# One transformer layer: pooling, differential attention, product-key expert feed-forward

A Trainium2 kernel in raw Bass, and a series of changes to it. Each change is traced through the code, then its result is given.

The kernel runs one layer over 512 tokens in four blocks of 128, with matmuls on pe, float32r high and low splits on act and dve or pool, and order made by explicit semaphores and drains. In the expert part, 20 and then 3 × 36 tiles of `downT` pass through `draw`, `dhi` and `dlo` to pe, and act stores their GELU to `ged`. In the same three passes dve routes one dense block per pass, and 16 batches of one-hot products build the gate matrix `gmat`. The fourth block is handled by rows: pool gathers expert rows into `d_ring` with indirect DMAs, and dve dots each row with `h2row` into a column of `pre_s`. `d_in` tells dve that a row has landed, and `dot_done` tells pool that a slot is free.

## The inputs

The reference program's inputs, by name, type and shape:

~~~text
x: float32 [1, 512, 1024]
c: float32 [1, 1024]
positions: int32 [1, 512]
norm_mix_gain: float32 [1, 1024]
norm_ffn_gain: float32 [1, 1024]
w_ada: float32 [1, 1024, 6144]
b_ada: float32 [1, 6144]
w_in: float32 [1, 1024, 4096]
w_gate: float32 [1, 1024, 2048]
b_gate: float32 [1, 2048]
pool_w: float32 [1, 4, 256, 256]
pool_scale: float32 [1, 1024]
lambda_q1: float32 [1, 64]
lambda_k1: float32 [1, 64]
lambda_q2: float32 [1, 64]
lambda_k2: float32 [1, 64]
attn_subln_gain: float32 [1, 1024]
w_branch_pool: float32 [1, 1024, 1024]
w_branch_attn: float32 [1, 1024, 1024]
w_out: float32 [1, 1024, 1024]
peer_w_query: float32 [1, 1024, 2048]
peer_sub_keys: float32 [1, 2, 128, 128]
peer_down: float32 [1, 16384, 1024]
peer_up: float32 [1, 16384, 1024]
final_norm_gain: float32 [1024]
~~~

## The kernel

This version passes the check below. Parts that the changes do not touch are left out, as marked.

~~~python
import concourse.bass as bass
from concourse import mybir
from contextlib import ExitStack
import numpy as np
P = 128
D = 1024
S = 512
KT = D // P
TB = S // P
CH = 256
HEADS = 8
HD = 64
ROT = 16
WINDOWS = (2, 4, 8, 16)
PADW = 16
NKEYS = 128
PH = 8
TOPK = 16
EPS = 1e-6
LAM_INIT = 0.8 - 0.6 * float(np.exp(-0.3 * 0))
DTB = 3
DT = DTB * P
ET = 128
UN = 16
BT = 8
GC = 16
GG = 8
DN0 = 20
DNA = 16
DNB = 20
DN = DNA + DNB
DR = 3
EXP_AT = 11
DROWS = 5
ROWS = 45
NEG = -3.0e38
MASKED = -1.0e30
MAGIC = 12582912.0
TWO_PI = (6.28125, 0.0019350051879882812, 3.0199157663446332e-07)
PI_BELOW = 3.1415925
C_ID, C_ROT, C_MASK, C_FREQ, C_INV, C_IOTA = 0, 128, 256, 384, 385, 401
C_W = 401 + 128
K_C, K_BADA, K_BGATE, K_PSCALE, K_GMIX, K_GFFN, K_SUBLN = 0, 8, 56, 72, 80, 88, 96
K_W = 104
STAGES = (("xp", 4), ("gateA", 4), ("pool", 1), ("branchP", 4), ("gateB", 4), ("q", 4), ("k", 4),
          ("v", 4), ("branchA", 4), ("out", 4), ("query", 8))
def chunk_plan():
    return [(s, c) for s, n in STAGES for c in range(n)]
CHUNKS = chunk_plan()
FIRST = {s: CHUNKS.index((s, 0)) for s, _ in STAGES}
def stream_plan():
    order = [("ada", j, r) for j in range(2) for r in range(4)]
    late = [("ada", j, r) for j in range(2, 6) for r in range(4)]
    for n in range(len(CHUNKS)):
        order.append(("w", n))
        if n >= FIRST["pool"] - 3 and late:
            order.append(late.pop(0))
    return order
STREAM = stream_plan()
AT = {item: n for n, item in enumerate(STREAM)}
RAW_SLOTS = 3
def after_batch(b):
    first = DNA + b + b // 4
    return [first] + ([first + 1] if b % 4 == 3 else [])
def rows_of_batch(b):
    return list(range(3 * b - 3, 3 * b)) if b else []
def tile_plan():
    tiles = []
    for s, c in CHUNKS:
        if s == "pool":
            tiles += [(s, n, "dve") for n in range(8)]
        elif s == "v":
            tiles += [(s, c * TB + tb, "act") for tb in range(TB)]
        else:
            who = "dve" if s in ("branchP", "branchA", "out") else "act"
            tiles += [(s, 2 * c + n, who) for n in range(2)]
    tiles += [("score", n, "act") for n in range(16)]
    tiles += [("h2tok", n, "dve") for n in range(2)]
    tiles += [("x1tok", n, "act") for n in range(8)]
    tiles += [("gaterow", n, "dve") for n in range(2)]
    return tiles
TILES = tile_plan()
TILE_AT = {(k, i): n for n, (k, i, _) in enumerate(TILES)}
def emptied(kind, index):
    n = TILE_AT[kind, index]
    who = TILES[n][2]
    return who, sum(1 for t in TILES[:n + 1] if t[2] == who)
def layer(nc, consts, chans, rows, xT_d, pos_d, subk_d, ada_d, wdram, downT, down, up, gmat, ged, x1d, gated, out):
    f32, f32r = mybir.dt.float32, mybir.dt.float32r
    i32, u32 = mybir.dt.int32, mybir.dt.uint32
    ALU, ACT, AX = mybir.AluOpType, mybir.ActivationFunctionType, mybir.AxisListType
    with ExitStack() as ctx:
        def sem(name):
            return ctx.enter_context(nc.semaphore(name))
        region = ctx.enter_context(nc.sbuf_tensor("region_base", [P, 1], f32))
        base = 64
        taken = [0]
        def place(name, shape, dt, kb):
            lead = int(kb * 1024) - base
            with ExitStack() as tmp:
                if lead > 0:
                    tmp.enter_context(nc.sbuf_tensor(name + "_lead", [P, lead // 4], f32))
                t = tmp.enter_context(nc.sbuf_tensor(name, shape, dt))
            return t
        low = [0.25]
        def small(name, shape, dt=f32):
            words = int(np.prod(shape[1:]))
            t = place(name, shape, dt, low[0])
            low[0] += ((words * 4 + 63) // 64) * 64 / 1024
            assert low[0] <= 12, low[0]
            return t
# ... lines 112 to 172 left out
        q2T = place("q2T", [P, 2 * PH, S], f32, 68)
        s_all = place("s_all", [P, TB, 2 * PH, NKEYS], f32, 12)
        oh_eq = place("oh_eq", [P, 2, 2, BT, P], f32r, 60)
        gstage = place("gstage", [P, 2, ET, GC], f32, 44)
        ohI_hi = place("ohI_hi", [P, 2, BT, P], f32r, 76)
        ohI_lo = place("ohI_lo", [P, 2, BT, P], f32r, 84)
        s_cur = place("s_cur", [P, 2 * PH, NKEYS], f32, 132)
        s_left = place("s_left", [P, 2 * PH, NKEYS], f32, 140)
        cand_left = place("cand_left", [P, PH, TOPK * TOPK], f32, 140)
        onehot = place("onehot", [P, PH, TOPK, TOPK], f32, 140)
        dot_junk = place("dot_junk", [P, D], f32, 140)
        cand = place("cand", [P, PH, TOPK, TOPK], f32, 148)
        draw = place("draw", [P, DR, D], f32, 156)
        dhi = place("dhi", [P, DR, KT, P], f32r, 168)
        dlo = [place(f"dlo{n}", [P, KT, P], f32r, kb) for n, kb in enumerate((92, 96, 185))]
        d_ring = [place(f"d_ring{n}", [P, D], f32, kb) for n, kb in enumerate((36, 40, 144, 148, 152))]
        x1stage = place("x1stage", [P, TB, D], f32, 164)
        uraw = place("uraw", [P, 4, D], f32, 20)
        uhi = place("uhi", [P, 4, D], f32r, 44)
        ulo = place("ulo", [P, 4, D], f32r, 60)
        gein = place("gein", [P, 4, DT], f32, 76)
        wf = place("wf", [P, 2, DT], f32, 82)
        w_hi = place("w_hi", [P, 4, DT], f32r, 85)
        w_lo = place("w_lo", [P, 4, DT], f32r, 91)
        gtile = place("gtile", [P, 2, DT // GC, GG * GC], f32, 100)
# ... lines 198 to 204 left out
        def scratch(name, shape, dt=f32):
            t = place(name, shape, dt, at[0])
            at[0] += ((int(np.prod(shape[1:])) * 4 + 63) // 64) * 64 / 1024
            assert at[0] <= 207, at
            return t
        h2row = scratch("h2row", [P, D])
        gate_row = scratch("gate_row", [P, D])
        idx3 = scratch("idx3", [P, P + UN], i32)
        assert 3 * ROWS <= P + UN
        share3 = scratch("share3", [P, P])
        picked = scratch("picked", [P, 3, P])
# ... lines 216 to 242 left out
        bank = ctx.enter_context(nc.psum_tensor("bank", [P, 8, S], f32))
# ... lines 244 to 283 left out
        pads = sem("pads")
        x1_stored = sem("x1_stored")
        cur_ready = sem("cur_ready")
        logit_ready = sem("logit_ready")
        exp_done = sem("exp_done")
        picked_ready = sem("picked_ready")
        pickT_ready = sem("pickT_ready")
        pickTs_ready = sem("pickTs_ready")
        gTlo_ready = sem("gTlo_ready")
        oh_ready = sem("oh_ready")
        gmm = sem("gmm")
        gbank_free = sem("gbank_free")
        g_stored = [sem(f"g_stored{n}") for n in range(2)]
        idx_ready = sem("idx_ready")
        draw_in = [sem(f"draw_in{n}") for n in range(DR)]
        uraw_in = [sem(f"uraw_in{n}") for n in range(4)]
        dhi_ready = sem("dhi_ready")
        dlo_ready = sem("dlo_ready")
        pre_done = sem("pre_done")
# ... lines 303 to 310 left out
        wf_ready = sem("wf_ready")
        whi_ready = sem("whi_ready")
        wlo_ready = sem("wlo_ready")
        zeros_ready = sem("zeros_ready")
        psum_done = sem("psum_done")
        idxd_ready = sem("idxd_ready")
        idxc_ready = sem("idxc_ready")
        pool_step = sem("pool_step")
        dve_step = sem("dve_step")
        d_in = [sem(f"d_in{n}") for n in range(DROWS)]
        u_in = [sem(f"u_in{n}") for n in range(8)]
        dot_done = sem("dot_done")
        sum_done = sem("sum_done")
        pre3_ready = sem("pre3_ready")
        gel3_ready = sem("gel3_ready")
        rows_free = sem("rows_free")
        x1b_in = sem("x1b_in")
        y_ready = sem("y_ready")
        ss_ready = sem("ss_ready")
# ... lines 330 to 332 left out
        def wait_emptied(eng, kind, index):
            who, n = emptied(kind, index)
            eng.wait_ge(act_emptied if who == "act" else dve_emptied, n)
        def raw_arrived(eng, n):
            eng.wait_ge(raw_in[n % RAW_SLOTS], 16 * (n // RAW_SLOTS + 1))
        def raw_w(n):
            return raw[:, AT["w", n] % RAW_SLOTS, :].rearrange("p (k n) -> p k n", k=KT)
        N_OP = dict(norm1=0, pooled=8, ya=16, o=24, merged=32, norm2=40)
        N_MEAN = dict(norm1=0, o=1, norm2=1 + HEADS)
        UNITS = [(h, qb) for h in range(HEADS) for qb in range(TB)]
        @block.sync
        def _(sp):
            sp.dma_start(cst[:, :], consts).then_inc(const_in, 16)
            sp.dma_start(chan[:, :], chans).then_inc(const_in, 16)
            sp.dma_start(xT[:, :, :], xT_d).then_inc(xT_in, 16)
            for n, item in enumerate(STREAM):
                if n >= RAW_SLOTS:
                    sp.wait_ge(raw_free, n - RAW_SLOTS + 1)
# ... lines 351 to 369 left out
            def load_down(i, j):
                sp.wait_ge(dlo_ready, i + 1)
                sp.dma_start(draw[:, (j + 1) % DR, :], downT[bass.ds(i, 1)].rearrange("a p n -> (a p) n"))\
                  .then_inc(draw_in[(j + 1) % DR], 16)
            for i in range(DN0):
                load_down(i, i)
            with sp.Fori(0, DTB) as tb:
                for j in range(DN):
                    load_down(tb * DN + DN0 + j, DN0 + j)
# ... lines 379 to 381 left out
                sp.dma_start(draw[:, slot, :], downT[n]).then_inc(draw_in[slot], 16)
            def load_up(i, slot):
                sp.wait_ge(ulo_ready, i + 1)
                sp.dma_start(uraw[:, slot, :], up[bass.ds(i * P, P), :]).then_inc(uraw_in[slot], 16)
            for n in range(2):
                sp.wait_ge(ge_stored[n], 16 * ET // 2)
                sp.wait_ge(g_stored[n], 16 + 16 * DT // GC // 2)
            sp.wait_ge(gmm, 2 + DTB * P // BT)
            sp.wait_ge(pre_done, ET)
            sp.dma_start(gain_row[:, :], rows[:, 0:D]).then_inc(x1b_in, 16)
            with sp.Fori(0, ET // UN) as it:
                for e in range(UN):
                    if e % GG == 0:
                        half = e // GG
                        sp.wait_ge(g_free, 2 * it + half + 1)
                        sp.dma_start(gtile[:, half],
                                     gmat[:, :, bass.ds(it * UN + e, GG), :]
                                     .rearrange("c p i t -> p c (i t)")).then_inc(g_in[half], 16)
                    sp.wait_ge(wf_ready, it * UN + e + 1)
                    sp.dma_start(gein[:, e % 4, :],
                                 ged[bass.ds(it * UN + e, 1)].rearrange("a p n -> (a p) n"))\
                      .then_inc(ge_in[e % 4], 16)
                    load_up(it * UN + e, e % 4)
# ... lines 405 to 416 left out
        def _(pe):
            def mm3(dst, lhi, llo, rhi, rlo, first, last):
                pe.matmul(dst, lhi, rhi, start=first, stop=False)
                pe.matmul(dst, lhi, rlo, start=False, stop=False)
                return pe.matmul(dst, llo, rhi, start=False, stop=last)
            def free_bank(t):
                if t >= 4:
                    wait_emptied(pe, *TILES[t - 4][:2])
            def mean(rhs, b=6):
                for k in range(len(rhs)):
                    last = pe.matmul(bank[:, b, :], ones[:, :], rhs[k], start=(k == 0),
                                     stop=(k == len(rhs) - 1))
                last.then_inc(mean_ready, 1)
            def ada_columns(j):
                pe.wait_ge(ada_acc, j + 1)
                if j:
                    pe.wait_ge(ada_done, j)
                for m in range(KT):
                    last = pe.matmul(bank[:, 7, m:m + 1], acc_ada[:, j % 2, m * P:(m + 1) * P],
                                     ones[:, 0:1], start=True, stop=True)
                last.then_inc(ada_col, 1)
            def rotate(n):
                pe.wait_ge(act_emptied, emptied("q", 0)[1] + n)
                if n >= 2:
                    pe.wait_ge(rot_used, n - 1)
                pe.matmul(bank[:, 4 + n % 2, :], rotm, q_raw[:, n % 2, :], start=True, stop=True)\
                  .then_inc(rot_ready, 1)
# ... lines 444 to 454 left out
                def scores(u):
                    h, qb = UNITS[u]
                    par, n = u % 2, (qb + 1) * P
                    if u >= 2:
                        pe.wait_ge(prob_ready, 2 * (u - 1))
                    else:
                        wait_emptied(pe, "v", 4 * TB - 1)
                    for c in range(2):
                        last = pe.matmul(bank[:, 2 * par + c, 0:n],
                                         qT[c * HD:(c + 1) * HD, h, qb * P:(qb + 1) * P],
                                         kT[c * HD:(c + 1) * HD, h, 0:n], start=True, stop=True)
                    last.then_inc(sc_ready, 1)
                def values(u):
                    h, qb = UNITS[u]
                    pe.wait_ge(trs_ready, u + 1)
                    if qb == 0 and h >= 2:
                        pe.wait_ge(o_ready, h - 1)
                    for kb in range(qb + 1):
                        last = pe.matmul(bank[:, 6 + h % 2, qb * P:(qb + 1) * P],
                                         v_t[:, kb, h * P:(h + 1) * P],
                                         combT[:, u % 2, kb * P:(kb + 1) * P],
                                         start=(kb == 0), stop=(kb == qb))
                    last.then_inc(pv_ready, 1)
# ... lines 478 to 496 left out
            def norm2_mean():
                pe.wait_ge(x1sq_ready, 1)
                mean([sq2[:, 0, :]])
# ... lines 500 to 577 left out
            wait_emptied(pe, "gaterow", 1)
            pe.sem_inc(gmm, 2)
            def down_products(i, j):
                pe.wait_ge(ge_ready, i + 1)
                pe.wait_ge(dlo_ready, i + DR + 1)
                slot = (j + 1) % DR
                for k in range(KT):
                    last = mm3(bank[:, 6 + j % 2, 0:DT], dhi[:, slot, k, :], dlo[slot][:, k, :],
                               r1_hi[:, k, 0:DT], r1_lo[:, k, 0:DT], k == 0, k == KT - 1)
                last.then_inc(pre_done, 1)
            for i in range(DN0):
                down_products(i, i)
            with pe.Fori(0, DTB) as tb:
                for j in range(DNA):
                    down_products(tb * DN + DN0 + j, DN0 + j)
                pe.wait_ge(picked_ready, tb + 1)
                for n in range(3):
                    last = pe.transpose(bank[:, 4, n * P:(n + 1) * P], picked[:, n, :], ident)
                last.then_inc(pickT_ready, 1)
                for b in range(P // BT):
                    par = b % 2
                    pe.wait_ge(oh_ready, tb * (P // BT) + b + 1)
                    pe.wait_ge(gbank_free, tb * (P // BT) + b + 1)
                    for n in range(BT):
                        dst = bank[:, 2 * par + n // 4, (n % 4) * P:(n % 4 + 1) * P]
                        pe.matmul(dst, oh_eq[:, par, 1, n, :], ohI_hi[:, par, n, :], start=True, stop=False)
                        last = pe.matmul(dst, oh_eq[:, par, 1, n, :], ohI_lo[:, par, n, :],
                                         start=False, stop=True)
                    last.then_inc(gmm, 1)
                    for j in after_batch(b):
                        down_products(tb * DN + DN0 + j, DN0 + j)
            pe.wait_ge(gbank_free, 2 + DTB * P // BT)
            pe.wait_ge(zeros_ready, 1)
            for b in range(2 * DTB):
                pe.matmul(bank[:, b, :], zeros[:, 0:P], zeros[:, :], start=True, stop=False)
            pe.sem_inc(up_done, 2)
            with pe.Fori(0, ET // UN) as it:
                for e in range(UN):
                    i, slot = it * UN + e, e % 4
                    pe.wait_ge(wlo_ready, i + 1)
                    pe.wait_ge(ulo_ready, i + 5)
                    for tb in range(DTB):
                        lh, ll = (x[:, slot, tb * P:(tb + 1) * P] for x in (w_hi, w_lo))
                        for half in range(2):
                            rh, rl = (x[:, slot, half * S:(half + 1) * S] for x in (uhi, ulo))
                            last = mm3(bank[:, 2 * tb + half, :], lh, ll, rh, rl, False, False)
                    last.then_inc(up_done, 1)
            for b in range(2 * DTB):
                last = pe.matmul(bank[:, b, :], zeros[:, 0:P], zeros[:, :], start=False, stop=True)
            last.then_inc(psum_done, 1)
        def w_done(eng, n):
            stage, c = CHUNKS[n]
            last = {"pool": 7, "v": c * TB + TB - 1}.get(stage, 2 * c + 1)
            eng.wait_ge(tile_ready, TILE_AT[stage, last] + 1)
        @block.scalar
        def _(act):
            def whi_make(n):
                if n >= len(CHUNKS):
                    return
                raw_arrived(act, AT["w", n])
                if n >= 2:
                    w_done(act, n - 2)
                act.activation(whi[:, n % 2], raw_w(n), ACT.Copy).then_inc(hi_ready, 1)
            def tile(kind, i):
                t = TILE_AT[kind, i]
                act.wait_ge(tile_ready, t + 1)
                return bank[:, t % 4, :]
            def root(n, scale, b=6, dst=rms1[:, :], ahead=0):
                act.wait_ge(mean_ready, n + 1)
                if n > ahead:
                    act.wait_ge(root_used, n - ahead)
                act.activation(dst, bank[:, b, :], ACT.Sqrt, bias=eps_t[:, :], scale=scale)\
                   .then_inc(root_ready, 1)
# ... lines 651 to 668 left out
            def attention():
                def exps(u):
                    h, qb = UNITS[u]
                    par, n = u % 2, (qb + 1) * P
                    act.wait_ge(max_ready, u + 1)
                    if u >= 2:
                        act.wait_ge(comb_ready, u - 1)
                    for c in range(2):
                        act.activation(prob[:, par, c, 0:n], bank[:, 2 * par + c, 0:n], ACT.Exp,
                                       bias=att_bias[:, par, c:c + 1], scale=HD ** -0.5,
                                       accum_out=att_sum[:, par, c:c + 1]).then_inc(prob_ready, 1)
                exps(0)
                exps(1)
                for u, (h, qb) in enumerate(UNITS):
# ... lines 683 to 685 left out
                    act.activation(combT[:, u % 2, 0:(qb + 1) * P], bank[:, 4 + u % 2, 0:(qb + 1) * P],
                                   ACT.Copy).then_inc(trs_ready, 1)
                    if qb == 0 and h:
                        act.wait_ge(pv_ready, u)
# ... lines 690 to 704 left out
            def split_o(h):
                act.wait_ge(part_ready, 16 + h + 1)
                act.activation(r1_hi[:, h, :], tmpo[:, h, :], ACT.Copy).then_inc(ahi_ready, 1)
            for n, (stage, c) in enumerate(CHUNKS):
                whi_make(n + 1)
# ... lines 710 to 728 left out
                elif stage == "pool":
                    for i in range(8):
                        src = tile(stage, i)
                        act.activation(ya_hi[:, i, :], src, ACT.Identity, bias=0.0,
                                       scale=chan[:, K_PSCALE + i:K_PSCALE + i + 1]).then_inc(ahi_ready, 1)
                elif stage in ("q", "k"):
                    for m in range(2):
                        i = 2 * c + m + (HEADS if stage == "k" else 0)
                        src = tile(stage, 2 * c + m)
                        if i >= 2:
                            act.wait_ge(rot_used, i - 1)
                        act.activation(q_raw[:, i % 2, :], src, ACT.Copy).then_inc(act_emptied, 1)
                elif stage == "v":
                    for tb in range(TB):
                        act.activation(v_t[:, tb, c * CH:(c + 1) * CH], tile(stage, c * TB + tb)[:, 0:CH],
                                       ACT.Copy).then_inc(act_emptied, 1)
                elif stage == "branchA":
                    for m in range(2):
                        i = 2 * c + m
                        act.wait_ge(part_ready, 24 + i + 1)
                        act.activation(hT_hi[:, i, :], tmpo[:, i, :], ACT.Copy).then_inc(ahi_ready, 1)
                elif stage == "out":
                    if c == 3:
# ... lines 752 to 760 left out
            for n in range(16):
                tb, g = n // 4, n % 4
                act.activation(s_all[:, tb, 4 * g:4 * g + 4, :].rearrange("p a b -> p (a b)"),
                               tile("score", n), ACT.Copy).then_inc(act_emptied, 1)
            for n in range(8):
                act.activation(x1stage[:, n // 2, (n % 2) * S:(n % 2 + 1) * S], tile("x1tok", n), ACT.Copy)\
                   .then_inc(act_emptied, 1)
            act.sem_inc(gbank_free, 2)
            wait_emptied(act, "gaterow", 1)
            def stage_scores(src):
                act.activation(s_cur[:, :, :].rearrange("p a b -> p (a b)"), src, ACT.Copy)\
                   .then_inc(cur_ready, 1)
            def exponentials(n):
                act.wait_ge(logit_ready, n + 1)
                act.activation(expo[:, :, :], logit[:, :, :], ACT.Exp).then_inc(exp_done, 1)
            for n in range(2):
                act.sem_inc(g_stored[n], 16)
            act.sem_inc(ge_ready, 2)
            def down_hi(j, tb=None):
                slot, use = (j + 1) % DR, (j + DR) // DR if (j + 1) % DR else (j + 1) // DR
                act.wait_ge(draw_in[slot], 16 * use if tb is None else tb * (16 * DN // DR) + 16 * use)
                act.activation(dhi[:, slot].rearrange("p a b -> p (a b)"), draw[:, slot, :], ACT.Copy)\
                   .then_inc(dhi_ready, 1)
            def down_tile(i, j, tb=None):
                act.wait_ge(pre_done, i + 1)
                if j >= 2:
                    act.wait_ge(ge_stored[j % 2], 16 * (j // 2) if tb is None
                                else tb * (16 * DN // 2) + 16 * (j // 2))
                act.activation(ge[:, j % 2, :], bank[:, 6 + j % 2, 0:DT], ACT.Gelu)\
                   .then_inc(ge_ready, 1)
                down_hi(j + DR, tb)
                act.drain()
                act.dma_start(ged[bass.ds(i, 1)].rearrange("a p n -> (a p) n"), ge[:, j % 2, :])\
                   .then_inc(ge_stored[j % 2], 16)
            act.drain()
            for j in range(DR):
                down_hi(j)
            stage_scores(s_all[:, DTB].rearrange("p a b -> p (a b)"))
            for j in range(DN0):
                if j == EXP_AT:
                    exponentials(0)
                down_tile(j, j)
            with act.Fori(0, DTB) as tb:
                stage_scores(s_all[:, bass.ds(tb, 1)].rearrange("p c a b -> p (c a b)"))
                for j in range(DNA):
                    if j == EXP_AT:
                        exponentials(tb + 1)
                    down_tile(tb * DN + DN0 + j, DN0 + j, tb)
                act.wait_ge(pickT_ready, tb + 1)
                act.activation(ijT[:, :, :].rearrange("p a b -> p (a b)"), bank[:, 4, 0:2 * P], ACT.Copy)
                act.activation(gT_hi[:, :], bank[:, 4, 2 * P:3 * P], ACT.Copy).then_inc(pickTs_ready, 1)
                for b in range(P // BT):
                    n, par, c = tb * (P // BT) + b, b % 2, b * BT // GC
                    if b * BT % GC == 0:
                        act.wait_ge(g_stored[c % 2], tb * (16 * P // GC // 2) + 16 * (c // 2 + 1))
                    act.wait_ge(gmm, n + 3)
                    for q in range(2):
                        t0 = b * BT % GC + 4 * q
                        last = act.activation(
                            gstage[:, c % 2, :, t0:t0 + 4].rearrange("p i t -> p t i"),
                            bank[:, 2 * par + q, :].rearrange("p (t i) -> p t i", t=4), ACT.Copy)
                    last.then_inc(gbank_free, 1)
                    if (b + 1) * BT % GC == 0:
                        act.drain()
                        act.dma_start(gmat[bass.ds(tb * (P // GC) + c, 1)].rearrange("a p i t -> (a p) i t"),
                                      gstage[:, c % 2]).then_inc(g_stored[c % 2], 16)
                    for j in after_batch(b):
                        down_tile(tb * DN + DN0 + j, DN0 + j, tb)
            def up_hi(count, slot):
                act.wait_ge(uraw_in[slot], count)
                act.activation(uhi[:, slot, :], uraw[:, slot, :], ACT.Copy).then_inc(uhi_ready, 1)
            act.wait_ge(zeros_ready, 1)
            for n in range(2):
                act.wait_ge(g_stored[n], 16 + 16 * DT // GC // 2)
            up_hi(16, 0)
            up_hi(16, 1)
            act.wait_ge(pre3_ready, 1)
            act.activation(gel3[:, :], pre3[:, 0:P], ACT.Gelu).then_inc(gel3_ready, 1)
            with act.Fori(0, ET // UN) as it:
                for e in range(UN):
                    i = it * UN + e
                    act.wait_ge(wf_ready, i + 5)
                    act.activation(w_hi[:, e % 4, :], wf[:, e % 2, :], ACT.Copy).then_inc(whi_ready, 1)
                    act.wait_ge(up_done, i + 1)
                    up_hi(it * (16 * UN // 4) + 16 * ((e + 2) // 4 + 1), (e + 2) % 4)
            for tb in (3, 0, 1, 2):
                act.wait_ge(y_ready, (tb + 1) % TB + 1)
                act.activation(junk[:, :], yrow[:, tb, :], ACT.Square, accum_out=fin_ss[:, 0, tb:tb + 1])
                act.drain()
            act.activation(fin_ss[:, 1, :], fin_ss[:, 0, :], ACT.Sqrt, bias=eps_t[:, :], scale=1.0 / D)\
               .then_inc(ss_ready, 1)
        @block.vector
        def _(dve):
# ... lines 854 to 872 left out
            def ada_finish(j):
                dve.wait_ge(ada_col, j + 1)
                dve.tensor_tensor(modc[:, j * KT:(j + 1) * KT], bank[:, 7, 0:KT],
                                  chan[:, K_BADA + j * KT:K_BADA + (j + 1) * KT], ALU.add)\
                   .then_inc(ada_done, 1)
            def wlo_make(n):
                if n >= len(CHUNKS):
                    return
                dve.wait_ge(hi_ready, n + 1)
                dve.tensor_tensor(wlo[:, n % 2], raw_w(n), whi[:, n % 2].bitcast(f32), ALU.subtract)\
                   .then_inc(lo_ready, 1)
# ... lines 884 to 897 left out
            def tile(kind, i):
                t = TILE_AT[kind, i]
                dve.wait_ge(tile_ready, t + 1)
                return bank[:, t % 4, :]
            def inverse_root(n, dst=rms1[:, :]):
                dve.wait_ge(root_ready, n + 1)
                dve.reciprocal(dst, dst)
                dve.drain()
            def lo_part(dst, src, hi, count, scalar=None, op=ALU.add):
                dve.wait_ge(ahi_ready, count)
                if scalar is None:
                    ins = dve.tensor_tensor(dst, src, hi.bitcast(f32), ALU.subtract)
                else:
                    ins = dve.scalar_tensor_tensor(dst, src, scalar, hi.bitcast(f32), op, ALU.subtract)
                return ins.then_inc(alo_ready, 1)
            dve.memset(ones[:, :], 1.0)
            dve.memset(eps_t[:, :], EPS)
# ... lines 915 to 995 left out
                def maxima(u):
                    h, qb = UNITS[u]
                    par, n = u % 2, (qb + 1) * P
                    dve.wait_ge(sc_ready, u + 1)
                    sc = bank[:, 2 * par:2 * par + 2, 0:n]
                    dve.tensor_tensor(sc[:, :, qb * P:n], sc[:, :, qb * P:n],
                                      mask.unsqueeze(1).broadcast_to([P, 2, P]), ALU.add)
                    dve.drain()
                    dve.tensor_reduce(att_max[:, par, :], sc, AX.X, ALU.max)
                    dve.drain()
                    dve.tensor_scalar(att_bias[:, par, :], att_max[:, par, :], -(HD ** -0.5), None, ALU.mult)\
                       .then_inc(max_ready, 1)
# ... lines 1008 to 1140 left out
            def route(n):
# ... lines 1142 to 1159 left out
                for x in range(2):
                    dve.tensor_tensor(onehot[:, :], best_f[:, x].unsqueeze(3).broadcast_to(grid),
                                      iota[:, 0:TOPK].unsqueeze(1).unsqueeze(1).broadcast_to(grid),
                                      ALU.is_equal)
                    dve.drain()
                    dve.tensor_tensor(onehot[:, :], onehot[:, :],
                                      top_f[:, :, x].unsqueeze(2).broadcast_to(grid), ALU.mult)
                    dve.drain()
                    dve.tensor_reduce(picked[:, x, :].rearrange("p (a b) -> p a b", a=PH), onehot[:, :],
# ... lines 1169 to 1174 left out
                dve.drain()
                return dve.tensor_tensor(picked[:, 2, :].rearrange("p (a b) -> p a b", a=PH),
                                         expo[:, :, :], expsum[:, :].unsqueeze(2)
                                         .broadcast_to([P, PH, TOPK]), ALU.mult)
            dve.wait_ge(cur_ready, 1)
            route(0)
            dve.drain()
            dve.scalar_tensor_tensor(idx3[:, 0:P], picked[:, 0, :], float(NKEYS), picked[:, 1, :],
                                     ALU.mult, ALU.add)
            dve.tensor_copy(share3[:, :], picked[:, 2, :])
            dve.drain()
            dve.sem_inc(idx_ready, 1)
            dve.sem_inc(dot_done, DROWS)
            with dve.Fori(0, DTB) as tb:
                dve.wait_ge(cur_ready, tb + 2)
                dve.sem_inc(dve_step, 1)
                route(tb + 1).then_inc(picked_ready, 1)
                dve.wait_ge(pickTs_ready, tb + 1)
                dve.tensor_tensor(gT_lo[:, :], bank[:, 4, 2 * P:3 * P], gT_hi[:, :].bitcast(f32),
                                  ALU.subtract)
                dve.drain()
                for b in range(P // BT):
                    par, t0 = b % 2, b * BT
                    pair = [P, 2, BT, P]
                    dve.wait_ge(gmm, tb * (P // BT) + b + 1)
                    dve.tensor_tensor(oh_eq[:, par], ijT[:, :, t0:t0 + BT].unsqueeze(3).broadcast_to(pair),
                                      iota.unsqueeze(1).unsqueeze(1).broadcast_to(pair), ALU.is_equal)
                    dve.drain()
                    for dst, g in ((ohI_hi, gT_hi), (ohI_lo, gT_lo)):
                        last = dve.tensor_tensor(dst[:, par], oh_eq[:, par, 0].bitcast(f32),
                                                 g[:, t0:t0 + BT].bitcast(f32).unsqueeze(2)
                                                 .broadcast_to([P, BT, P]), ALU.mult)
                    last.then_inc(oh_ready, 1)
                    for k in rows_of_batch(b):
                        dve.wait_ge(d_in[k % DROWS], tb * (16 * ROWS // DROWS) + 16 * (k // DROWS + 1))
                        dve.tensor_tensor_reduce(out=dot_junk[:, :], in0=d_ring[k % DROWS][:, :],
                                                 in1=h2row[:, :], scale=1.0, scalar=0.0, op0=ALU.mult,
                                                 op1=ALU.add, accum_out=pre_s[:, k:k + 1])\
                           .then_inc(dot_done, 1)
                        dve.drain()
                dve.tensor_copy(pre3[:, bass.ds(tb * ROWS, ROWS)], pre_s[:, :])
                dve.drain()
            dve.sem_inc(pre3_ready, 1)
            dve.sem_inc(rows_free, 1)
            dve.wait_ge(pre_done, ET)
            dve.memset(zeros[:, :].bitcast(f32), 0.0)
            dve.memset(accum[:, :], 0.0)
            dve.drain()
            for s_, n in ((zeros_ready, 1), (wf_ready, 4), (ulo_ready, 4), (g_free, 2), (sum_done, 8)):
                dve.sem_inc(s_, n)
            def up_lo(n, slot):
                dve.wait_ge(uhi_ready, n + 1)
                dve.tensor_tensor(ulo[:, slot, :], uraw[:, slot, :], uhi[:, slot, :].bitcast(f32),
                                  ALU.subtract).then_inc(ulo_ready, 1)
# ... lines 1229 to 1232 left out
            with dve.Fori(0, ET // UN) as it:
                dve.tensor_copy(wexp_s[:, :], wexp[:, bass.ds(it * UN, UN)])
                dve.drain()
                for e in range(UN):
# ... lines 1237 to 1257 left out
            for tb in (3, 0, 1, 2):
                src = accum[:, :] if tb == 3 else bank[:, 2 * tb:2 * tb + 2, :].rearrange("p a b -> p (a b)")
                dve.tensor_tensor(yrow[:, tb, :], src, gate_row[:, :], ALU.mult)
                dve.drain()
# ... lines 1262 to 1270 left out
        def _(pool):
            pool.sem_inc(dlo_ready, DR)
            def down_lo(i, j):
                slot = (j + 1) % DR
                pool.wait_ge(dhi_ready, i + 1)
                pool.tensor_tensor(dlo[slot][:, :, :].rearrange("p a b -> p (a b)"), draw[:, slot, :],
                                   dhi[:, slot].rearrange("p a b -> p (a b)").bitcast(f32), ALU.subtract)\
                    .then_inc(dlo_ready, 1)
            for i in range(DN0 + DR):
                down_lo(i, i)
            with pool.Fori(0, DTB) as tb:
                for j in range(DNA):
                    down_lo(tb * DN + DN0 + DR + j, DN0 + DR + j)
                pool.wait_ge(idx_ready, 1)
                pool.wait_ge(dot_done, tb * ROWS + DROWS)
                pool.sem_inc(pool_step, 1)
                pool.tensor_copy(idxd[:, :], idx3[:, bass.ds(tb * ROWS, ROWS)]).then_inc(idxd_ready, 1)
                pool.wait_ge(idxd_ready, tb + 1)
                pool.sem_inc(pool_step, 1)
                pool.wait_ge(picked_ready, tb + 1)
                def gather(k):
                    pool.wait_ge(dot_done, tb * ROWS + k + 1)
                    pool.sem_inc(pool_step, 1)
                    pool.indirect_dma_start(
                        out=d_ring[k % DROWS][:, :], out_offset=None, in_=down,
                        in_offset=bass.IndirectOffsetOnAxis(ap=idxd[:, k:k + 1], axis=0))\
                        .then_inc(d_in[k % DROWS], 16)
                for k in range(DROWS):
                    gather(k)
                for b in range(P // BT):
                    for k in rows_of_batch(b):
                        if k + DROWS < ROWS:
                            gather(k + DROWS)
                    for j in after_batch(b):
                        down_lo(tb * DN + DN0 + DR + j, DN0 + DR + j)
            pool.wait_ge(rows_free, 1)
            pool.wait_ge(pre_done, ET)
            pool.wait_ge(sum_done, 8)
            pool.sem_inc(pool_step, 1)
            pool.tensor_copy(idxc[:, :], idx3[:, 0:UN]).then_inc(idxc_ready, 1)
            with pool.Fori(0, ET // UN) as it:
                pool.wait_ge(idxc_ready, it + 1)
                pool.sem_inc(pool_step, 1)
                for e in range(UN):
                    slot = e % 8
                    pool.wait_ge(sum_done, it * UN + e + 1)
                    pool.sem_inc(pool_step, 1)
                    pool.indirect_dma_start(
                        out=u_ring[:, slot, :], out_offset=None, in_=up,
                        in_offset=bass.IndirectOffsetOnAxis(ap=idxc[:, e:e + 1], axis=0))\
                        .then_inc(u_in[slot], 16)
                for slot in range(8):
                    pool.wait_ge(u_in[slot], it * (16 * UN // 8) + 16 * (UN // 8))
                pool.sem_inc(pool_step, 1)
                pool.tensor_copy(idxc[:, :], idx3[:, bass.ds((it + 1) * UN, UN)]).then_inc(idxc_ready, 1)
def constants():
    c = np.zeros((P, C_W), np.float32)
# ... lines 1328 to 1341 left out
def kernel(**inputs):
# ... lines 1343 to 1345 left out
    def chunks(w):
        n = w.shape[1]
        return np.ascontiguousarray(w.reshape(KT, P, n // CH, CH).transpose(2, 1, 0, 3).reshape(n // CH, P, KT * CH))
    def columns(v):
        return v.reshape(-1, P).T
# ... lines 1351 to 1376 left out
    t = {k: nc.dram_tensor("in_" + k, v.shape, mybir.dt.from_np(v.dtype), kind="ExternalInput").ap()
         for k, v in arrays.items()}
    gmat = nc.dram_tensor("gmat", (DT // GC, P, ET, GC), mybir.dt.float32, kind="Internal").ap()
    ged = nc.dram_tensor("ged", (ET, P, DT), mybir.dt.float32, kind="Internal").ap()
    gated = nc.dram_tensor("gated", (P, D), mybir.dt.float32, kind="Internal").ap()
    x1d = nc.dram_tensor("x1d", (P, TB, D), mybir.dt.float32, kind="Internal").ap()
    out = nc.dram_tensor("out", (TB, P, D), mybir.dt.float32, kind="ExternalOutput").ap()
# ... lines 1384 to 1389 left out
~~~

## The check

Each version is built for the chip and then run in the instruction-level simulator with its race detector on. The run must end, and the outputs must be finite and agree with the reference within bounds. A version can fail by a data race (a PSUM bank conflict among them), a semaphore race, a deadlock, NaN or inf, wrong values, a read of memory that it has not written, or a refusal by the build. The simulator fills memory that was never written with NaN and refuses most reads of bytes that still belong to an earlier tile.

## Change 1, to the kernel above

~~~diff
--- before.py
+++ after.py
@@ -26,12 +26,13 @@
 GC = 16
 GG = 8
 DN0 = 20
-DNA = 16
-DNB = 20
+DNA = 12
+DNB = 24
 DN = DNA + DNB
 DR = 3
-EXP_AT = 11
+EXP_AT = 10
 DROWS = 5
+NEXT_AT = 10
 ROWS = 45
 NEG = -3.0e38
 MASKED = -1.0e30
@@ -60,8 +61,8 @@
 AT = {item: n for n, item in enumerate(STREAM)}
 RAW_SLOTS = 3
 def after_batch(b):
-    first = DNA + b + b // 4
-    return [first] + ([first + 1] if b % 4 == 3 else [])
+    first = DNA + b * DNB * BT // P
+    return list(range(first, DNA + (b + 1) * DNB * BT // P))
 def rows_of_batch(b):
     return list(range(3 * b - 3, 3 * b)) if b else []
 def tile_plan():
@@ -185,7 +186,7 @@
         draw = place("draw", [P, DR, D], f32, 156)
         dhi = place("dhi", [P, DR, KT, P], f32r, 168)
         dlo = [place(f"dlo{n}", [P, KT, P], f32r, kb) for n, kb in enumerate((92, 96, 185))]
-        d_ring = [place(f"d_ring{n}", [P, D], f32, kb) for n, kb in enumerate((36, 40, 144, 148, 152))]
+        d_ring = [place(f"d_ring{n}", [P, D], f32, kb) for n, kb in enumerate((12, 16, 144, 148, 152))]
         x1stage = place("x1stage", [P, TB, D], f32, 164)
         uraw = place("uraw", [P, 4, D], f32, 20)
         uhi = place("uhi", [P, 4, D], f32r, 44)
@@ -290,7 +291,9 @@
         pickT_ready = sem("pickT_ready")
         pickTs_ready = sem("pickTs_ready")
         gTlo_ready = sem("gTlo_ready")
-        oh_ready = sem("oh_ready")
+        eq_ready = sem("eq_ready")
+        ohhi_ready = sem("ohhi_ready")
+        ohlo_ready = sem("ohlo_ready")
         gmm = sem("gmm")
         gbank_free = sem("gbank_free")
         g_stored = [sem(f"g_stored{n}") for n in range(2)]
@@ -596,7 +599,8 @@
                 last.then_inc(pickT_ready, 1)
                 for b in range(P // BT):
                     par = b % 2
-                    pe.wait_ge(oh_ready, tb * (P // BT) + b + 1)
+                    pe.wait_ge(ohhi_ready, tb * (P // BT) + b + 1)
+                    pe.wait_ge(ohlo_ready, tb * (P // BT) + b + 1)
                     pe.wait_ge(gbank_free, tb * (P // BT) + b + 1)
                     for n in range(BT):
                         dst = bank[:, 2 * par + n // 4, (n % 4) * P:(n % 4 + 1) * P]
@@ -799,9 +803,9 @@
             for j in range(DN0):
                 if j == EXP_AT:
                     exponentials(0)
+                    stage_scores(s_all[:, 0].rearrange("p a b -> p (a b)"))
                 down_tile(j, j)
             with act.Fori(0, DTB) as tb:
-                stage_scores(s_all[:, bass.ds(tb, 1)].rearrange("p c a b -> p (c a b)"))
                 for j in range(DNA):
                     if j == EXP_AT:
                         exponentials(tb + 1)
@@ -809,6 +813,14 @@
                 act.wait_ge(pickT_ready, tb + 1)
                 act.activation(ijT[:, :, :].rearrange("p a b -> p (a b)"), bank[:, 4, 0:2 * P], ACT.Copy)
                 act.activation(gT_hi[:, :], bank[:, 4, 2 * P:3 * P], ACT.Copy).then_inc(pickTs_ready, 1)
+                def onehot_lo(b):
+                    act.wait_ge(eq_ready, tb * (P // BT) + b + 1)
+                    for n in range(BT):
+                        t0 = b * BT + n
+                        last = act.activation(ohI_lo[:, b % 2, n, :], oh_eq[:, b % 2, 0, n, :].bitcast(f32),
+                                              ACT.Copy, scale=gT_lo[:, t0:t0 + 1].bitcast(f32))
+                    last.then_inc(ohlo_ready, 1)
+                onehot_lo(0)
                 for b in range(P // BT):
                     n, par, c = tb * (P // BT) + b, b % 2, b * BT // GC
                     if b * BT % GC == 0:
@@ -820,12 +832,16 @@
                             gstage[:, c % 2, :, t0:t0 + 4].rearrange("p i t -> p t i"),
                             bank[:, 2 * par + q, :].rearrange("p (t i) -> p t i", t=4), ACT.Copy)
                     last.then_inc(gbank_free, 1)
+                    if b + 1 < P // BT:
+                        onehot_lo(b + 1)
                     if (b + 1) * BT % GC == 0:
                         act.drain()
                         act.dma_start(gmat[bass.ds(tb * (P // GC) + c, 1)].rearrange("a p i t -> (a p) i t"),
                                       gstage[:, c % 2]).then_inc(g_stored[c % 2], 16)
                     for j in after_batch(b):
                         down_tile(tb * DN + DN0 + j, DN0 + j, tb)
+                    if b == NEXT_AT:
+                        stage_scores(s_all[:, bass.ds(tb + 1, 1)].rearrange("p c a b -> p (c a b)"))
             def up_hi(count, slot):
                 act.wait_ge(uraw_in[slot], count)
                 act.activation(uhi[:, slot, :], uraw[:, slot, :], ACT.Copy).then_inc(uhi_ready, 1)
@@ -1198,13 +1214,12 @@
                     pair = [P, 2, BT, P]
                     dve.wait_ge(gmm, tb * (P // BT) + b + 1)
                     dve.tensor_tensor(oh_eq[:, par], ijT[:, :, t0:t0 + BT].unsqueeze(3).broadcast_to(pair),
-                                      iota.unsqueeze(1).unsqueeze(1).broadcast_to(pair), ALU.is_equal)
+                                      iota.unsqueeze(1).unsqueeze(1).broadcast_to(pair), ALU.is_equal)\
+                       .then_inc(eq_ready, 1)
                     dve.drain()
-                    for dst, g in ((ohI_hi, gT_hi), (ohI_lo, gT_lo)):
-                        last = dve.tensor_tensor(dst[:, par], oh_eq[:, par, 0].bitcast(f32),
-                                                 g[:, t0:t0 + BT].bitcast(f32).unsqueeze(2)
-                                                 .broadcast_to([P, BT, P]), ALU.mult)
-                    last.then_inc(oh_ready, 1)
+                    dve.tensor_tensor(ohI_hi[:, par], oh_eq[:, par, 0].bitcast(f32),
+                                      gT_hi[:, t0:t0 + BT].bitcast(f32).unsqueeze(2)
+                                      .broadcast_to([P, BT, P]), ALU.mult).then_inc(ohhi_ready, 1)
                     for k in rows_of_batch(b):
                         dve.wait_ge(d_in[k % DROWS], tb * (16 * ROWS // DROWS) + 16 * (k // DROWS + 1))
                         dve.tensor_tensor_reduce(out=dot_junk[:, :], in0=d_ring[k % DROWS][:, :],
~~~

The change moves the ohI_lo product to act, stages s_cur earlier, moves two d_ring slots and redistributes the down tiles. Two things are to be checked: whether each stage_scores call finds s_cur no longer read and its s_all slice not yet overwritten by d_ring, and whether onehot_lo's eq_ready waits order oh_eq, gT_lo and ohI_lo without a circular wait among act, dve, pe and pool.

`stage_scores(s_all[:, 0]...)` follows `exponentials(0)`, whose `logit_ready` wait is also the only dve signal act takes between these two stagings in the kernel above, which passes, so that wait already covers the reads of `s_cur`. Inside a pass, staging at `b == NEXT_AT` follows the `pickT_ready` wait; pe raises that after `picked_ready`, set by the last instruction of `route(tb + 1)`. Slots 0 and 1 at 12 to 20 KB cover `s_all[:, 0]` alone. Gathers wait for `picked_ready`, which dve raises after `cur_ready` reached 2. Slices 1 to 3, at 20 to 44 KB, meet no slot.

dve drains `gT_lo` before `oh_eq` raises `eq_ready`. It rewrites `gT_lo` in the next pass behind `pickTs_ready`, which act raises after this pass's products, and batch b's half of `oh_eq` two batches later on a `gmm` count covering pe's batch b, which had waited for `ohlo_ready`. Before `onehot_lo(b + 1)` act has waited for pe's batch b, so the `ohI_lo` half of batch b - 1 is free.

`onehot_lo(b + 1)` needs dve's rows through 3b - 1. For b = 1 that row is among the first five gathers, ahead of batch 0; for larger b pool gathers it in batch b - 1, after row 3b - 6 and after the `down_lo` calls of batch b - 2, which act has already fed. The chain ends in finished work.

Verdict: it passes the check.

Result: the version passed the check.

## Change 2, to the kernel above

~~~diff
--- before.py
+++ after.py
@@ -63,7 +63,7 @@
     first = DNA + b + b // 4
     return [first] + ([first + 1] if b % 4 == 3 else [])
 def rows_of_batch(b):
-    return list(range(3 * b - 3, 3 * b)) if b else []
+    return list(range(2 * b, 2 * b + 2)) if b < 4 else list(range(3 * b - 4, 3 * b - 1))
 def tile_plan():
     tiles = []
     for s, c in CHUNKS:
~~~

The change gives batches 0 to 3 two rows each and later batches three, starting at row 0, while ROWS and DROWS stay as they are. Two things are to be checked: whether dot_done rises in each pass by as much as the waits at tb * ROWS + DROWS assume, and whether every column of pre_s is written by a dot before the copy into pre3.

`dve.sem_inc(dot_done, DROWS)` starts the count at 5, and each dot adds one. The new `rows_of_batch` yields 4 × 2 + 12 × 3 = 44 rows, numbered 0 to 43, while `ROWS` is still 45. After the first pass `dot_done` is 49. Pool's wait in pass 1 asks for 45 + 5 = 50, so that wait has no supplier: a stall is one fault.

The printed writer of `pre_s` is `accum_out=pre_s[:, k:k + 1]`, which now fills columns 0 to 43. `dve.tensor_copy(pre3[:, bass.ds(tb * ROWS, ROWS)], pre_s[:, :])` moves 45 columns, so it reads column 44, which no dot has written.

This copy is met first. In pass 0 pool gathers rows 0 to 44, the last once 40 dots are done, so every dot through row 43 gets its data. dve then drains and goes straight to the copy with no further wait, whatever pool later awaits in pass 1. The read of column 44 is refused. On a chip it would feed leftover bytes to `pre3`.

Verdict: it reads memory that it has not written, or goes out of bounds.

Result: the version read memory that it had not written, or went out of bounds.

~~~text
RuntimeError: Attempt to read data for sbuf tensor pre_s (id: 238) accessed memory that's potentially conflicting with
  - rms1 (line 103, 
~~~

## Change 3, to the kernel above

~~~diff
--- before.py
+++ after.py
@@ -1282,7 +1282,7 @@
                 for j in range(DNA):
                     down_lo(tb * DN + DN0 + DR + j, DN0 + DR + j)
                 pool.wait_ge(idx_ready, 1)
-                pool.wait_ge(dot_done, tb * ROWS + DROWS)
+                pool.wait_ge(dot_done, tb * ROWS + 2)
                 pool.sem_inc(pool_step, 1)
                 pool.tensor_copy(idxd[:, :], idx3[:, bass.ds(tb * ROWS, ROWS)]).then_inc(idxd_ready, 1)
                 pool.wait_ge(idxd_ready, tb + 1)
~~~

The change lowers the dot_done count that pool awaits before copying the next pass's row indices into idxd, from tb * ROWS + DROWS to tb * ROWS + 2. Two things are to be checked: whether the previous pass's last gathers have all finished reading idxd before the copy rewrites it, and whether each gather still starts only after the dot that read its d_ring slot has finished.

`dot_done` starts at 5, so `tb * ROWS + 2` is reached with three dots of the previous pass, rows 42 to 44, still open. Their gathers read `idxd`. Ahead of the wait, however, pool runs 16 `down_lo` calls of the new pass, and the last needs the `dhi_ready` that act raises in its tile j = 15. At j = 11 act runs `exponentials(tb + 1)`, which waits for `logit_ready` at `tb + 2`.

The loops over `DTB` on act, pe and pool raise no `logit_ready`; it is the handover from dve's `route(tb + 1)`, whose end consumes `expo`. In dve's program that route follows all 45 rows of the previous pass, each behind its own `d_in` wait. So every old gather has landed before `idxd` is rewritten. In pass 0 there is none.

The waits inside `gather` are untouched. Gather k needs `tb * ROWS + k + 1`, which is 45·tb + k - 4 finished dots. Slot k % 5 was last read by row k - 5, or for k below 5 by row k + 40 of the previous pass, and that dot brings the total to exactly this number.

Verdict: it passes the check.

Result: the version passed the check.

## Change 4, on top of change 1

~~~diff
--- before.py
+++ after.py
@@ -391,6 +391,7 @@
                 sp.wait_ge(g_stored[n], 16 + 16 * DT // GC // 2)
             sp.wait_ge(gmm, 2 + DTB * P // BT)
             sp.wait_ge(pre_done, ET)
+            sp.wait_ge(cur_ready, 2 + DTB)
             sp.dma_start(gain_row[:, :], rows[:, 0:D]).then_inc(x1b_in, 16)
             with sp.Fori(0, ET // UN) as it:
                 for e in range(UN):
~~~

The change makes sp wait for cur_ready to reach 2 + DTB before it loads gain_row ahead of the up loop. Two things are to be checked: whether the stage_scores calls on act raise cur_ready to 2 + DTB in all, and whether everything act needs to reach the last of those calls is independent of the transfers that sp issues after this wait.

act raises `cur_ready` once in each `stage_scores`. It calls it for `s_all[:, DTB]` before the tiles, for `s_all[:, 0]` at j = `EXP_AT` = 10 of the first 20 tiles, and at `b == NEXT_AT` = 10 in each of three passes over 16 batches. That makes 1 + 1 + 3 = 5, and `2 + DTB` is 5, so the count is reached exactly.

The last call stands in pass 2, batch 10. Just above the new line sp already waits for both `g_stored` semaphores at `16 + 16 * DT // GC // 2` = 208. act seeds each with 16 and adds 16 for each of 12 stores; the final store follows batch 15 of pass 2, behind an `act.drain()` and later in act's program than the last staging.

So whenever sp reaches the new wait, the fifth increment has been made. The `downT` tiles that act needs up to there were issued earlier in sp's program, while `gain_row`, `gtile`, `gein` and `uraw` come afterwards and serve later work. sp holds back nothing on which act's count depends, so no circle can form.

Verdict: it passes the check.

Result: the version passed the check.
